# A change to a kernel

A Trainium2 kernel in raw Bass. Each change is traced through the code before it is run; then its result is given, and at the end why.

## The inputs

From the reference program:

~~~python
D_MODEL = 1024
BATCH = 1
SEQ = 512
DEPTH = 2
HEAD_DIM = 64
A_HEADS = 8
A_KV_HEADS = 2
B_HEADS = 8
B_KV_HEADS = 2
IDX_HEADS = 8
IDX_DIM = 64
WINDOW = 128
BLOCK = 128
TOPK_MAX = 256
ROPE_THETA = 10000.0
D_FF = ((-(-8 * D_MODEL // 3)) + 255) // 256 * 256
ALPHA = (2.0 * DEPTH) ** 0.25
BETA = (8.0 * DEPTH) ** -0.25
A_Q = A_HEADS * HEAD_DIM
A_KV = A_KV_HEADS * HEAD_DIM
B_Q = B_HEADS * HEAD_DIM
B_KV = B_KV_HEADS * HEAD_DIM
I_Q = IDX_HEADS * IDX_DIM
I_K = IDX_DIM
I_W = IDX_HEADS
_PIECES = [A_Q, A_KV, A_KV, B_Q, B_KV, B_KV, I_Q, I_K]
SPLITS = [int(v) for v in np.cumsum(_PIECES)]
D_IN = SPLITS[-1] + I_W
kernel_name = "hybrid_swa_sink_dsa_deepnorm_adaln"
_drawn_inputs = setup_inputs
def setup_inputs(seed: int = 0) -> dict:
    key = jax.random.key(seed)
    ks = jax.random.split(key, 20)
    f32 = jnp.float32
    nrm = lambda k, shape, s: jax.random.normal(k, shape, f32) * s
    x = nrm(ks[0], (BATCH, SEQ, D_MODEL), 1.0)
    c = nrm(ks[1], (BATCH, D_MODEL), 1.0)
    offset = jax.random.randint(ks[2], (BATCH, 1), 0, 1024, dtype=jnp.int32)
    positions = offset + jnp.arange(SEQ, dtype=jnp.int32)[None, :]
    w_ada = nrm(ks[3], (DEPTH, D_MODEL, 6 * D_MODEL), 0.5 * D_MODEL ** -0.5)
    b_ada = nrm(ks[4], (DEPTH, 6 * D_MODEL), 0.01)
    col_scale = np.ones((D_IN,), np.float32)
    col_scale[SPLITS[1]:SPLITS[2]] = BETA
    col_scale[SPLITS[4]:SPLITS[5]] = BETA
    w_in = nrm(ks[5], (DEPTH, D_MODEL, D_IN), D_MODEL ** -0.5) * jnp.asarray(col_scale)
    attn_sinks = nrm(ks[6], (DEPTH, A_HEADS), 1.0)
    g_a = 1.0 + nrm(ks[7], (DEPTH, A_Q), 0.02)
    g_b = 1.0 + nrm(ks[8], (DEPTH, B_Q), 0.02)
    w_o = nrm(ks[9], (DEPTH, A_Q + B_Q, D_MODEL), BETA * (A_Q + B_Q) ** -0.5)
    ln1_g = 1.0 + nrm(ks[10], (DEPTH, D_MODEL), 0.02)
    ln1_b = nrm(ks[11], (DEPTH, D_MODEL), 0.02)
    w_gate = nrm(ks[12], (DEPTH, D_MODEL, D_FF), D_MODEL ** -0.5)
    w_up = nrm(ks[13], (DEPTH, D_MODEL, D_FF), D_MODEL ** -0.5)
    w_down = nrm(ks[14], (DEPTH, D_FF, D_MODEL), BETA * D_FF ** -0.5)
    ln2_g = 1.0 + nrm(ks[15], (DEPTH, D_MODEL), 0.02)
    ln2_b = nrm(ks[16], (DEPTH, D_MODEL), 0.02)
    return {"x": x, "c": c, "positions": positions, "w_ada": w_ada, "b_ada": b_ada,
            "w_in": w_in, "attn_sinks": attn_sinks, "g_a": g_a, "g_b": g_b, "w_o": w_o,
            "ln1_g": ln1_g, "ln1_b": ln1_b, "w_gate": w_gate, "w_up": w_up, "w_down": w_down,
            "ln2_g": ln2_g, "ln2_b": ln2_b}
def setup_inputs(seed=0):
    import zlib
    import numpy as np
    out = dict(_drawn_inputs(seed))
    spreads = {}
    factors = {'attn_sinks': 4.013, 'g_a': 6.032, 'g_b': 5.72}
    for name, (base, spread) in spreads.items():
        noise = np.random.default_rng([zlib.crc32(name.encode()), seed]).standard_normal(out[name].shape)
        drawn = base * np.exp(spread * noise) if base else spread * noise
        out[name] = __import__('jax').numpy.asarray(drawn.astype(out[name].dtype))
    for name, factor in factors.items():
        out[name] = (out[name] * factor).astype(out[name].dtype)
    return out
~~~

## The kernel

This version passes the check below. Parts that the changes do not touch are left out, as marked.

~~~python
from contextlib import ExitStack
import numpy as np
import concourse.bass as bass
from concourse import mybir
F32 = mybir.dt.float32
F32R = mybir.dt.float32r
I32 = mybir.dt.int32
ALU = mybir.AluOpType
ACT = mybir.ActivationFunctionType
P = 128
D_MODEL, SEQ, DEPTH = 1024, 512, 2
HD = 64
HEADS = 8
KV_HEADS = 2
PAIRS = HEADS // KV_HEADS
TOPK = min(256, SEQ // 4)
D_FF = ((-(-8 * D_MODEL // 3)) + 255) // 256 * 256
ALPHA = (2.0 * DEPTH) ** 0.25
LN_EPS, RMS_EPS = 1e-5, 1e-6
ROPE_THETA = 10000.0
T = SEQ // P
KD = D_MODEL // P
HALF = D_MODEL // 2
FC = D_FF // P
FG = (12, FC - 12)
PW = 1024
CW = (512, 328, 512, 256, 512)
CK = (2, 2, 2, 4, 2)
CP = tuple(KD // k for k in CK)
C0P = tuple(sum(CP[:c]) for c in range(5))
WO_P = sum(CP)
GU_P = (WO_P + 8, WO_P + 8 + 2 * FG[0] + FG[0])
DN_P = (GU_P[0] + 2 * FG[0], GU_P[1] + 2 * FG[1])
NP = DN_P[1] + FG[1]
RING = 4
assert NP % RING == 0 and NP == 92 and D_MODEL == 1024 and SEQ == 512
PHASES = [(C0P[c], CP[c]) for c in range(5)] + [(WO_P, 4), (WO_P + 4, 4)]
for _g in range(2):
    PHASES += [(DN_P[_g], FG[_g] // 2), (DN_P[_g] + FG[_g] // 2, FG[_g] // 2)]
# ... lines 40 to 56 stand in the diff
NEG = -1.0e38
def keys_of(unit):
    kind, t = unit
    lo = max(t - 1, 0) * P if kind == "A" else 0
    return lo, (t + 1) * P
def build_trunk(nc, x, c_col, positions, inv_freq, weights, w_ada, b_ada, ln_col, ln_row, sinks, g_col, out):
    with ExitStack() as ctx:
        def sb(name, shape, dt=F32, on=ctx):
            return on.enter_context(nc.sbuf_tensor(name, shape, dt))
        def sem(name):
            return ctx.enter_context(nc.semaphore(name))
        bank = [ctx.enter_context(nc.psum_tensor(f"bank{i}", [P, 512], F32)) for i in range(8)]
        w_raw = sb("w_raw", [P, RING, PW])
        w_hi = sb("w_hi", [P, RING, PW], F32R)
        w_lo = sb("w_lo", [P, RING, PW], F32R)
        xs = sb("xs", [P, T, D_MODEL])
        hT_hi = sb("hT_hi", [P, KD, SEQ], F32R)
        hT_lo = sb("hT_lo", [P, KD, SEQ], F32R)
        scratch = sb("scratch", [P, PW])
# ... lines 76 to 82 left out
        band = sb("band", [P, 2 * P])
# ... lines 84 to 90 left out
        gcol = sb("gcol", [P, DEPTH, 2, 4])
        nsink = sb("nsink", [P, DEPTH, HEADS])
        stats = sb("stats", [P, T, 2, 6])
        mean_var = sb("mean_var", [P, T, 2])
# ... lines 95 to 100 stand in the diff
        recip = sb("recip", [P, 2, HEADS])
        top8 = sb("top8", [P, T, 8])
# ... lines 103 to 110 stand in the diff
            pT = sb("pT", [P, PT_RING, 512], on=att)
            y = sb("y", [P, 2, 512], on=att)
        rel = pq[:, 0]
        prob = pq[:, 1]
# ... lines 115 to 132 left out
        hi_ready = sem("hi_ready")
        lo_ready = sem("lo_ready")
        piece_used = sem("piece_used")
        tile_done = sem("tile_done")
        x_transposed = sem("x_transposed")
        coef_ready = sem("coef_ready")
        h_scaled_dve = sem("h_scaled_dve")
        h_scaled_act = sem("h_scaled_act")
# ... lines 141 to 146 stand in the diff
        idx_scored = sem("idx_scored")
        relu_done = sem("relu_done")
        idx_acc = sem("idx_acc")
# ... lines 150 to 155 left out
        pT_act = sem("pT_act")
        pT_dve = sem("pT_dve")
        av_done = sem("av_done")
        rs_asked = sem("rs_asked")
        rs_done = sem("rs_done")
        y_ready = sem("y_ready")
        y_transposed = sem("y_transposed")
        y_scaled = sem("y_scaled")
        yT_hi = sem("yT_hi")
        yT_lo = sem("yT_lo")
        z_done = sem("z_done")
        xhat_ready = sem("xhat_ready")
        affine_done = sem("affine_done")
# ... lines 169 to 180 left out
        rope_table = sem("rope_table")
        def converted(l, p):
# ... lines 183 to 188 stand in the diff
            if t < T - 1:
                eng.wait_ge(tile_done, l * 33 + 3 * q + t + 1)
            else:
                eng.wait_ge(piece_used, used(l, PHASES[q][0] + PHASES[q][1] - 1))
# ... lines 193 to 198 left out
        def at_chunk(l, c, t):
            return 20 * l + 4 * c + t + 1
        def at_head(l, u, h):
            return 64 * l + 8 * u + h + 1
        def at_unit(l, u):
            return 8 * l + u + 1
        def at_z(l, q, t):
            return 24 * l + 4 * (q - WO0) + t + 1
        def rs_index(l, r):
            return 16 * l + r
# ... lines 209 to 301 left out
        def _(pe):
            nc.tensor.sem_inc(piece_used, RING)
            def wait_piece(l, p):
                pe.wait_ge(hi_ready, converted(l, p))
                pe.wait_ge(lo_ready, converted(l, p))
            def split_product(dst, a_hi, a_lo, b_hi, b_lo, first, last):
                pe.matmul(dst, a_hi, b_hi, start=first, stop=False)
                pe.matmul(dst, a_hi, b_lo, start=False, stop=False)
                return pe.matmul(dst, a_lo, b_hi, start=False, stop=last)
# ... lines 311 to 374 left out
            def project_first(l):
                p0, n = PHASES[0]
                for pair in range(2):
                    for j in range(n):
# ... lines 379 to 381 left out
                        for t in (2 * pair, 2 * pair + 1):
# ... lines 383 to 386 left out
                            rows = slice(t * P, (t + 1) * P)
                            for kk in range(CK[0]):
                                k = j * CK[0] + kk
                                cols = slice(kk * CW[0], (kk + 1) * CW[0])
                                m = split_product(bank[BANKS[0] + t][:], hT_hi[:, k, rows], hT_lo[:, k, rows],
                                                  w_hi[:, s, cols], w_lo[:, s, cols], k == 0, k == KD - 1)
                            if t == T - 1:
                                m.then_inc(piece_used, 1)
                            elif j == n - 1:
                                m.then_inc(tile_done, 1)
                        if pair == 0 and j == 1:
                            transpose_x(2 * l, T - 1, 4)
            def project(l, c, j0, j1):
                def wait_tile(t):
                    if c == 1:
                        pe.wait_ge(h_scaled_dve, scaled_dve(2 * l, T - 1))
                        pe.wait_ge(h_scaled_act, at_tile(2 * l, T - 1))
# ... lines 404 to 410 stand in the diff
                elif c == 2:
# ... lines 412 to 421 stand in the diff
                m.then_inc(qk_transposed, 1)
            def index_scores(l):
                for i, t in enumerate(IDX_TILES):
                    for h in range(HEADS):
                        n = 24 * l + 8 * i + h
                        if i == 0 and h < 4:
                            pe.wait_ge(qk_ready, at_chunk(l, 1, T - 1))
# ... lines 429 to 431 left out
                        pe.matmul(bank[4 + h % 4][:, 0:(t + 1) * P], qT[g:g + HD, 0, h // 2, t * P:(t + 1) * P],
                                  kT[g:g + HD, 0, 0:(t + 1) * P], start=True, stop=True).then_inc(idx_scored, 1)
            def head_scores(l, u, h):
                kind, t = UNITS[u]
                lo, hi = keys_of(UNITS[u])
# ... lines 437 to 450 stand in the diff
                pe.wait_ge(probs, at_head(l, u, h))
                if before := back(u, h, 2):
                    wait_pT(pe, l, *before)
                n = 8 * u + h
                for b in range((hi - lo) // P):
# ... lines 456 to 458 left out
            def head_values(l, u, h):
                kind, t = UNITS[u]
                lo, hi = keys_of(UNITS[u])
                wait_pT(pe, l, u, h)
                if h == 0:
# ... lines 464 to 498 stand in the diff
                def wait_turn(j, i):
                    pe.wait_ge(hi_ready, i * 4 + converted(l, GU_P[g] + j))
                    pe.wait_ge(lo_ready, i * 4 + converted(l, GU_P[g] + j))
                    pe.wait_ge(gate_read if j % 2 == 0 else gu_ready, i * 2 + (gu_before(l, g) + j // 2 + 1))
                def product(j, cols):
# ... lines 504 to 573 left out
            for l in range(DEPTH):
# ... lines 575 to 582 left out
                project(l, 2, 2, 4)
                project(l, 3, 0, 2)
                for t in range(T):
# ... lines 586 to 592 stand in the diff
                    wait_pT(pe, l, 7, 6)
# ... lines 594 to 596 left out
                def wait_wo0(t):
                    pe.wait_ge(yT_lo, at_unit(l, 7))
# ... lines 599 to 613 left out
                for t in range(T):
                    finish_tile(l, WO1, t, hT_hi, hT_lo, wait_wo1)
                    if t == 0:
                        pe.wait_ge(z_done, at_z(l, WO0, T - 1))
# ... lines 618 to 626 left out
        def _(act):
            conv = [0]
            def convert(l, upto):
                while conv[0] < min(l * NP + upto, DEPTH * NP):
# ... lines 631 to 637 stand in the diff
                act.wait_ge(x_transposed, at_tile(stage, t))
# ... lines 639 to 641 left out
                if t == 0 and stage % 2 == 1:
                    act.wait_ge(yT_lo, at_unit(stage // 2, 7))
# ... lines 644 to 652 left out
                convert(stage // 2, upto)
                act.wait_ge(h_scaled_act, at_tile(stage, t))
                act.wait_ge(h_scaled_dve, scaled_dve(stage, t))
                nc.scalar.activation(hT_hi[:, :, t * P:(t + 1) * P],
                                     scratch[:].rearrange("p (k s) -> p k s", k=KD), ACT.Copy).then_inc(h_hi, 1)
            def evacuate(l, c, t):
                wait_phase(act, l, c, t)
                src = bank[BANKS[c] + t]
                if c in (0, 2, 4):
                    if c == 4:
                        act.wait_ge(idx_acc, 24 * (l + 1))
                    elif l > 0 and c == 0:
                        act.wait_ge(qk_transposed, at_chunk(l - 1, 4, t))
                    elif l > 0:
                        act.wait_ge(p_transposed, 64 * l)
                    nc.scalar.activation(pq[:, (c // 2) % 2, t, :], src[:], ACT.Copy).then_inc(proj_evac, 1)
                elif c == 1:
                    if l > 0:
                        act.wait_ge(qk_transposed, at_chunk(l - 1, 3, t))
                    for d in range(2):
# ... lines 673 to 684 stand in the diff
                    act.wait_ge(idx_scored, 24 * (l + 1))
                n = (4, 2, 4, 1, 4)[c]
                cols = slice(t * P, (t + 1) * P)
                if c in (1, 3):
                    dst = kT[:, 0:2, cols] if c == 1 else kT[:, 2:3, cols]
                else:
                    dst = qT[:, (c // 2) % 2, :, cols]
                nc.scalar.activation(dst, bank[qk_bank(c, t)][:, 0:n * P].rearrange("p (j s) -> p j s", j=n), ACT.Copy)\
                    .then_inc(qk_ready, 1)
            def relu(l, i, h):
                n = 24 * l + 8 * i + h
                act.wait_ge(idx_scored, n + 1)
                if 8 * i + h >= P_RING:
                    act.wait_ge(idx_acc, n - P_RING + 1)
# ... lines 699 to 703 left out
            def exponential(l, u, h):
                lo, hi = keys_of(UNITS[u])
# ... lines 706 to 708 left out
                nc.scalar.activation(p, p, ACT.Exp, scale=-1.0, bias=nmax[:, u % 2, h:h + 1],
                                     accum_out=rowsum[:, u % 2, h:h + 1]).then_inc(probs, 1)
            def copy_p(l, u, h):
                lo, hi = keys_of(UNITS[u])
                act.wait_ge(p_transposed, at_head(l, u, h))
                if before := back(u, h, PT_RING):
                    act.wait_ge(av_done, at_head(l, *before))
                nc.scalar.activation(pT[:, h % PT_RING, 0:hi - lo], bank[6 + h % 2][:, 0:hi - lo], ACT.Copy)\
                    .then_inc(pT_act, 1)
# ... lines 718 to 732 stand in the diff
                        if h == 7 and UNITS[u][0] == "A":
                            sink_weight(l, u)
                    if 0 <= i - LAG_T < 64:
# ... lines 736 to 749 stand in the diff
                s0 = slot(l, p0)
                with act.Fori(0, FG[g] // 2) as i:
                    for f in range(2):
                        act.wait_ge(piece_used, i * 4 + used(l, p0 + 2 * f))
                        nc.scalar.activation(silu_g[:, f, :], bank[GU_BANK[g] + 2 * f][:], ACT.Silu)\
                            .then_inc(gate_read, 1)
                        for j in (2 * f + 4, 2 * f + 5):
                            s = (s0 + j) % RING
                            act.wait_ge(raw_in[s], i * 16 + 16 * ((l * NP + p0 + j) // RING + 1))
                            act.wait_ge(piece_used, i * 4 + (l * NP + p0 + j + 1))
                            nc.scalar.activation(w_hi[:, s, :], w_raw[:, s, :], ACT.Copy).then_inc(hi_ready, 1)
# ... lines 761 to 777 left out
            for l in range(DEPTH):
# ... lines 779 to 794 left out
                for t in range(T):
                    evacuate(l, 3, t)
                convert(l, C0P[4] + 3)
                for t in range(T):
                    copy_qk(l, 2, t)
# ... lines 800 to 807 stand in the diff
                for t in range(2):
# ... lines 809 to 823 left out
        def _(dve):
# ... lines 825 to 827 left out
            def step(ins):
                steps[0] += 1
                ins.then_inc(dve_step, 1)
                dve.wait_ge(dve_step, steps[0])
            def convert(l, upto):
# ... lines 833 to 840 stand in the diff
                    n = g * KD + k
# ... lines 842 to 863 left out
            def h_coefficients(stage):
                l, second = stage // 2, stage % 2
                sh, sc = mod[:, 6 * l + 3 * second, :], mod[:, 6 * l + 3 * second + 1, :]
                nc.vector.scalar_tensor_tensor(out=hcoef[:, stage, 0, :], in0=sc, scalar=1.0,
                                               in1=lnc[:, stage, 0, :], op0=ALU.add, op1=ALU.mult)
                step(nc.vector.scalar_tensor_tensor(out=hcoef[:, stage, 1, :], in0=sc, scalar=1.0,
                                                    in1=lnc[:, stage, 1, :], op0=ALU.add, op1=ALU.mult))
                nc.vector.tensor_tensor(hcoef[:, stage, 1, :], hcoef[:, stage, 1, :], sh, ALU.add)\
                    .then_inc(coef_ready, 1)
                dve.wait_ge(coef_ready, stage + 1)
# ... lines 874 to 880 stand in the diff
                nc.vector.tensor_tensor(scratch[:].rearrange("p (k s) -> p k s", k=KD),
                                        ident[:].unsqueeze(1).to_broadcast([P, KD, P]),
                                        mod[:, g, :].unsqueeze(2).to_broadcast([P, KD, P]), ALU.mult)\
# ... lines 884 to 906 left out
            def rope(l, c, t):
# ... lines 908 to 921 left out
                nc.vector.tensor_tensor(v, a, b, ALU.add).then_inc(roped, 1)
            def add_index_head(l, i, h):
                t = IDX_TILES[i]
                w = (t + 1) * P
                n = 24 * l + 8 * i + h
# ... lines 927 to 937 stand in the diff
                    own = scores[:, SC_AT[t] + t * P:SC_AT[t] + w]
                    step(nc.vector.tensor_tensor(own, own, band[:, P:2 * P], ALU.add))
            def top_rounds(r0, r1):
                for r in range(r0, r1):
                    for t in IDX_TILES:
                        sc = scores[:, SC_AT[t]:SC_AT[t] + (t + 1) * P]
                        steps[0] += 1
                        if r > 0:
                            dve.wait_ge(dve_step, steps[0] - 3)
                        nc.vector.max(top8[:, t, :], sc).then_inc(dve_step, 1)
                    for t in IDX_TILES:
                        sc = scores[:, SC_AT[t]:SC_AT[t] + (t + 1) * P]
                        steps[0] += 1
                        dve.wait_ge(dve_step, steps[0] - 3)
                        nc.vector.match_replace(out=sc, in_to_replace=top8[:, t, :], in_values=sc, imm_value=TAKEN)\
# ... lines 953 to 960 stand in the diff
                n = 8 * u + h
                dve.wait_ge(scored, at_head(l, u, h))
                if n >= P_RING:
                    dve.wait_ge(p_transposed, at_head(l, u, h) - P_RING)
                else:
                    dve.wait_ge(qk_transposed, at_chunk(l, 2, T - 1))
                if h == 0 and u >= 2:
                    dve.wait_ge(probs, at_head(l, u - 2, 7))
                if kind == "A":
# ... lines 970 to 978 stand in the diff
                lo, hi = keys_of(UNITS[u])
                dve.wait_ge(p_transposed, at_head(l, u, h))
                if before := back(u, h, PT_RING):
                    dve.wait_ge(av_done, at_head(l, *before))
                nc.vector.tensor_copy(pT[:, h % PT_RING, 0:hi - lo], bank[6 + h % 2][:, 0:hi - lo]).then_inc(pT_dve, 1)
# ... lines 984 to 987 left out
            def norm_y(l, u):
                kind, t = UNITS[u]
# ... lines 990 to 992 left out
                if kind == "A":
                    dve.wait_ge(sink_exp, 4 * l + u + 1)
                    step(nc.vector.tensor_tensor(es[:, b, :], rowsum[:, b, :], es[:, b, :], ALU.add))
                    total = es[:, b, :]
                step(nc.vector.reciprocal(recip[:, b, :], total))
# ... lines 998 to 1037 stand in the diff
                cols = slice(half * HALF, (half + 1) * HALF)
                wait_phase(dve, l, q, t)
                nc.vector.tensor_tensor(ztmp[:], bank[BANKS[q] + t][:], gt_row[:, cols], ALU.mult)\
# ... lines 1041 to 1045 left out
                if q in (WO0, WO1, DN10, DN11):
                    steps[0] += 1
                    nc.vector.bn_stats(stats[:, t, half, :], xs[:, t, cols]).then_inc(dve_step, 1)
# ... lines 1049 to 1133 left out
            def rope_signs():
# ... lines 1135 to 1137 left out
                nc.vector.tensor_scalar(sin_t[:, :, 0:32], s, -1.0, None, ALU.mult)
                nc.vector.tensor_copy(sin_t[:, :, 32:64], s)
# ... lines 1140 to 1175 stand in the diff
                s0 = slot(l, p0)
                with_ada = (l, g) == (0, 0)
                def low_half(i, j):
                    s = (s0 + j) % RING
                    dve.wait_ge(hi_ready, i * 4 + converted(l, p0 + j))
                    nc.vector.tensor_tensor(w_lo[:, s, :], w_raw[:, s, :], w_hi[:, s, :].bitcast(F32),
                                            ALU.subtract).then_inc(lo_ready, 1)
# ... lines 1183 to 1235 left out
            for l in range(DEPTH):
# ... lines 1237 to 1252 left out
                convert(l, C0P[2] + 2)
                for t in range(T):
                    rope(l, 1, t)
                convert(l, C0P[2] + 3)
# ... lines 1257 to 1265 stand in the diff
                convert(l, C0P[4] + 1)
                for t in range(T):
                    rope(l, 2, t)
# ... lines 1269 to 1278 stand in the diff
                    take_mod(3, 4)
                gate_diagonal(l, 0)
# ... lines 1281 to 1345 left out
        cols = slice(half * HALF, (half + 1) * HALF)
# ... lines 1347 to 1377 left out
    rows = np.stack([np.stack([g, b]) for l in range(DEPTH)
                     for g, b in ((ln1_g[l], ln1_b[l]), (ln2_g[l], ln2_b[l]))])
    before = np.concatenate([np.stack([one, zero])[None], rows[:-1]])
# ... lines 1381 to 1403 left out
~~~

## The check

Each version is built for the chip and then run in the instruction-level simulator with its race detector on. The run must end, and the outputs must be finite and agree with the reference within bounds. A version can fail by a data race, a semaphore race, a deadlock, NaN or inf, wrong values, a read of memory that it has not written, or a refusal by the build. The simulator fills memory that was never written with NaN and refuses most reads of bytes that still belong to an earlier tile.

## Change 1, to the kernel above

~~~diff
--- before.py
+++ after.py
@@ -40,17 +40,23 @@
 WO0, WO1, DN00, DN01, DN10, DN11 = range(5, 11)
 BANKS = {0: 0, 1: 4, 2: 0, 3: 0, 4: 0, WO0: 0, WO1: 4, DN00: 0, DN01: 4, DN10: 4, DN11: 0}
 GU_BANK = (4, 0)
-UNITS = [("A", t) for t in range(T)] + [("B", 0), ("B", 3), ("B", 2), ("B", 1)]
+UNITS = [("A", t) for t in range(T)] + [("B", 0), ("B", 1), ("B", 3), ("B", 2)]
 IDX_TILES = (3, 2, 1)
-SC_AT = (0, 128, 384, 768)
-SC_W = 1280
+SC_AT = (None, 0, 256, 640)
+SC_W = 1152
 P_RING = 4
-S_BANKS = (3, 4, 5)
+S_BANKS = (3, 4)
+QB_BANK = 5
 PT_RING = 4
 DVE_HEADS = (3, 7)
 LAG_T, LAG_V = 3, 5
-ROPE_AT, QB_AT = (1, 3, 5, 7), (5, 7, 9, 11)
-LAG_NORM, LAG_SCALE, LAG_Y, LAG_GAIN, LAG_HI, LAG_LO = 6, 7, 9, 10, 11, 12
+LAG_NORM, LAG_ROOT, LAG_SCALE, LAG_Y, LAG_SPLIT = 6, 7, 8, 9, 10
+QB_STEPS = tuple(1 + 7 * n // 3 for n in range(T * CP[4]))
+ROPE_AT = tuple(QB_STEPS[CP[4] * t + CP[4] - 1] + 2 for t in range(T))
+QB_AT = tuple(r + 3 for r in ROPE_AT)
+WO_AT = (42, 47, 52, 57)
+MASKS_AT = 40
+EARLY_ROUNDS = 5
 SH1, SC1, GT1, SH2, SC2, GT2 = range(6)
 TAKEN = -3.3e38
 CUT = -3.1e38
@@ -95,6 +101,7 @@
         rs_in = sb("rs_in", [P, 32])
         rs_out = sb("rs_out", [P, 32])
         minus_half = sb("minus_half", [P, 1])
+        mean_sq = sb("mean_sq", [P, 2, 1])
         rowsum = sb("rowsum", [P, 2, HEADS])
         nmax = sb("nmax", [P, 2, HEADS])
         es = sb("es", [P, 2, HEADS])
@@ -103,8 +110,9 @@
         with ExitStack() as att:
             pq = sb("pq", [P, 2, T, 512], on=att)
             pk = sb("pk", [P, T, 256], on=att)
-            v_b = sb("v_b", [P, T, P + HEADS], on=att)
-            v_a = sb("v_a", [P, T, P], on=att)
+            v_b = sb("v_b", [P, T, P + HD], on=att)
+            v_a = sb("v_a", [P, T, P + HD], on=att)
+            wi = sb("wi", [P, T, HEADS], on=att)
             qT = sb("qT", [P, 2, PAIRS, SEQ], on=att)
             kT = sb("kT", [P, 3, SEQ], on=att)
             scores = sb("scores", [P, SC_W], on=att)
@@ -141,6 +149,8 @@
         h_hi = sem("h_hi")
         h_lo = sem("h_lo")
         proj_evac = sem("proj_evac")
+        y_normed = sem("y_normed")
+        y_squared = sem("y_squared")
         roped = sem("roped")
         qk_transposed = sem("qk_transposed")
         qk_ready = sem("qk_ready")
@@ -183,6 +193,10 @@
             return l * NP + p + 1
         def used(l, p):
             return RING + l * NP + p + 1
+        def gained(p):
+            l, j = p // NP, (p % NP - WO_P) % 4
+            return [(slice(kk * 512, (kk + 1) * 512), gcol[:, l, j // 2, (2 * j + kk) % 4:(2 * j + kk) % 4 + 1])
+                    for kk in range(2)]
         def slot(l, p):
             return (l * NP + p) % RING
         def wait_phase(eng, l, q, t):
@@ -404,7 +418,16 @@
                     else:
                         pe.wait_ge(proj_evac, at_chunk(l, (None, None, 0, 2, 3)[c], t))
                 accumulate(l, c, j0, j1, hT_hi, hT_lo, CK[c], CW[c], wait_tile)
-            def transpose_qk(l, c, t):
+            def wait_bank2(l, before):
+                kind, n = before
+                if kind == "y":
+                    pe.wait_ge(yT_hi, at_unit(l, n))
+                    pe.wait_ge(yT_lo, at_unit(l, n))
+                elif kind == "qb":
+                    pe.wait_ge(qk_ready, at_chunk(l, 4, n))
+                else:
+                    pe.wait_ge(proj_evac, at_chunk(l, 3, T - 1))
+            def transpose_qk(l, c, t, before=None):
                 pe.wait_ge(roped, at_chunk(l, c, t))
                 if c == 0:
                     pe.wait_ge(proj_evac, at_chunk(l, 1, t))
@@ -412,10 +435,8 @@
                     pe.wait_ge(relu_done, 24 * (l + 1))
                 elif c < 4:
                     pe.wait_ge(qk_ready, at_chunk(l, c - 1, t))
-                elif t == 0:
-                    pe.wait_ge(proj_evac, at_chunk(l, 4, 2))
-                else:
-                    pe.wait_ge(qk_ready, at_chunk(l, 4, t - 1))
+                else:
+                    wait_bank2(l, before)
                 for j in range((4, 2, 4, 1, 4)[c]):
                     src = pk[:, t, j * P:(j + 1) * P] if c in (1, 3) else pq[:, (c // 2) % 2, t, j * P:(j + 1) * P]
                     m = pe.transpose(bank[qk_bank(c, t)][:, j * P:(j + 1) * P], src, ident[:])
@@ -437,14 +458,14 @@
                 n = 8 * u + h
                 if n < len(S_BANKS):
                     pe.wait_ge(qk_ready, at_chunk(l, 3, T - 1))
-                    pe.wait_ge(proj_evac, at_chunk(l, 4, T - 1))
+                    pe.wait_ge(proj_evac, at_chunk(l, 3, T - 1))
                 else:
                     pe.wait_ge(masked, at_head(l, u, h) - len(S_BANKS))
-                if (u, h) == (4, 0):
-                    pe.wait_ge(qk_ready, at_chunk(l, 4, T - 1))
+                if kind == "B" and h == 0:
+                    pe.wait_ge(qk_ready, at_chunk(l, 4, t))
                 g = 64 * (h % 2)
                 q, k = (1, 2) if kind == "A" else (0, 1)
-                pe.matmul(bank[S_BANKS[n % 3]][:, 0:hi - lo], qT[g:g + HD, q, h // 2, t * P:(t + 1) * P],
+                pe.matmul(bank[S_BANKS[n % len(S_BANKS)]][:, 0:hi - lo], qT[g:g + HD, q, h // 2, t * P:(t + 1) * P],
                           kT[g:g + HD, k, lo:hi], start=True, stop=True).then_inc(scored, 1)
             def transpose_p(l, u, h):
                 lo, hi = keys_of(UNITS[u])
@@ -464,35 +485,55 @@
                     if u >= 2:
                         pe.wait_ge(y_ready, at_unit(l, u - 2))
                     else:
-                        pe.wait_ge(proj_evac, at_chunk(l, 4, T - 1))
+                        pe.wait_ge(proj_evac, at_chunk(l, 3, T - 1))
                 v = v_a if kind == "A" else v_b
                 g = 64 * (h % 2)
                 nb = (hi - lo) // P
+                w = P if h < HEADS - 1 else HD
                 for b in range(nb):
-                    m = pe.matmul(bank[u % 2][:, h * HD:(h + 1) * HD], pT[:, h % PT_RING, b * P:(b + 1) * P],
-                                  v[:, lo // P + b, g:g + HD], start=b == 0, stop=b == nb - 1)
+                    m = pe.matmul(bank[u % 2][:, h * HD:h * HD + w], pT[:, h % PT_RING, b * P:(b + 1) * P],
+                                  v[:, lo // P + b, g:g + w], start=b == 0, stop=b == nb - 1)
                 m.then_inc(av_done, 1)
-            def transpose_y(l, u):
+            def transpose_y(l, u, before):
                 pe.wait_ge(y_ready, at_unit(l, u))
-                if u == 0:
-                    pe.wait_ge(qk_ready, at_chunk(l, 4, T - 1))
-                else:
-                    pe.wait_ge(y_scaled, at_unit(l, u - 1))
+                wait_bank2(l, before)
                 for j in range(4):
                     m = pe.transpose(bank[2][:, j * P:(j + 1) * P], y[:, u % 2, j * P:(j + 1) * P], ident[:])
                 m.then_inc(y_transposed, 1)
+            def project_qb(l, t, j):
+                p = PHASES[4][0] + j
+                if t == 0:
+                    wait_piece(l, p)
+                if j == 0 and t > 0:
+                    pe.wait_ge(proj_evac, at_chunk(l, 4, t - 1))
+                rows = slice(t * P, (t + 1) * P)
+                s = slot(l, p)
+                for kk in range(CK[4]):
+                    k = j * CK[4] + kk
+                    cols = slice(kk * CW[4], (kk + 1) * CW[4])
+                    m = split_product(bank[QB_BANK][:], hT_hi[:, k, rows], hT_lo[:, k, rows],
+                                      w_hi[:, s, cols], w_lo[:, s, cols], k == 0, k == KD - 1)
+                if t == T - 1:
+                    m.then_inc(piece_used, 1)
+                elif j == CP[4] - 1:
+                    m.then_inc(tile_done, 1)
             def attention(l):
+                in_bank2 = ("chunk", 3)
                 for i in range(64 + LAG_Y):
                     if i < 64:
                         head_scores(l, i // 8, i % 8)
                     if 0 <= i - LAG_T < 64:
                         transpose_p(l, (i - LAG_T) // 8, (i - LAG_T) % 8)
+                    if i in QB_STEPS:
+                        project_qb(l, QB_STEPS.index(i) // CP[4], QB_STEPS.index(i) % CP[4])
                     if 0 <= i - LAG_V < 64:
                         head_values(l, (i - LAG_V) // 8, (i - LAG_V) % 8)
                     if i in QB_AT:
-                        transpose_qk(l, 4, QB_AT.index(i))
+                        transpose_qk(l, 4, QB_AT.index(i), in_bank2)
+                        in_bank2 = ("qb", QB_AT.index(i))
                     if (i - LAG_Y) % 8 == 7 and i > LAG_Y:
-                        transpose_y(l, (i - LAG_Y) // 8)
+                        transpose_y(l, (i - LAG_Y) // 8, in_bank2)
+                        in_bank2 = ("y", (i - LAG_Y) // 8)
             def gate_up(l, g):
                 s0 = slot(l, GU_P[g])
                 b0 = GU_BANK[g]
@@ -586,7 +627,6 @@
                     transpose_qk(l, 2, t)
                 for t in range(T):
                     transpose_qk(l, 3, t)
-                project(l, 4, 0, 4)
                 attention(l)
                 if l == 0:
                     pe.wait_ge(masked, at_head(l, 7, 7))
@@ -631,7 +671,13 @@
                     p = conv[0]
                     act.wait_ge(raw_in[p % RING], 16 * (p // RING + 1))
                     act.wait_ge(piece_used, p + 1)
-                    nc.scalar.activation(w_hi[:, p % RING, :], w_raw[:, p % RING, :], ACT.Copy).then_inc(hi_ready, 1)
+                    if WO_P <= p % NP < WO_P + 8:
+                        for cols, gain in gained(p):
+                            m = nc.scalar.activation(w_hi[:, p % RING, cols], w_raw[:, p % RING, cols], ACT.Copy,
+                                                     scale=gain)
+                    else:
+                        m = nc.scalar.activation(w_hi[:, p % RING, :], w_raw[:, p % RING, :], ACT.Copy)
+                    m.then_inc(hi_ready, 1)
                     conv[0] += 1
             def build_h(stage, t, b0, upto):
                 act.wait_ge(coef_ready, stage + 1)
@@ -673,12 +719,14 @@
                         nc.scalar.activation(pk[:, t, d * HD:(d + 1) * HD], src[:, 0:HD], ACT.Copy)
                     nc.scalar.activation(pk[:, t, P:2 * P], src[:, HD:HD + P], ACT.Copy)
                     nc.scalar.activation(v_b[:, t, 0:P], src[:, HD + P:HD + 2 * P], ACT.Copy)
-                    nc.scalar.activation(v_b[:, t, P:P + HEADS], src[:, HD + 2 * P:HD + 2 * P + HEADS], ACT.Copy,
+                    nc.scalar.activation(v_b[:, t, P:P + HD], src[:, HD + P:2 * HD + P], ACT.Copy)
+                    nc.scalar.activation(wi[:, t, :], src[:, HD + 2 * P:HD + 2 * P + HEADS], ACT.Copy,
                                          scale=HEADS ** -0.5 * HD ** -0.5).then_inc(proj_evac, 1)
                 else:
                     act.wait_ge(qk_transposed, at_chunk(l, 1, t))
                     nc.scalar.activation(pk[:, t, 0:P], src[:, 0:P], ACT.Copy)
-                    nc.scalar.activation(v_a[:, t, :], src[:, P:2 * P], ACT.Copy).then_inc(proj_evac, 1)
+                    nc.scalar.activation(v_a[:, t, 0:P], src[:, P:2 * P], ACT.Copy)
+                    nc.scalar.activation(v_a[:, t, P:P + HD], src[:, P:P + HD], ACT.Copy).then_inc(proj_evac, 1)
             def copy_qk(l, c, t):
                 act.wait_ge(qk_transposed, at_chunk(l, c, t))
                 if c == 4 and t == 0:
@@ -718,15 +766,24 @@
             def sink_weight(l, u):
                 act.wait_ge(sink_diff, 4 * l + u + 1)
                 nc.scalar.activation(es[:, u % 2, :], es[:, u % 2, :], ACT.Exp).then_inc(sink_exp, 1)
+            def square_y(l, u):
+                act.wait_ge(y_normed, at_unit(l, u))
+                nc.scalar.activation(bank[u % 2][:], y[:, u % 2, :], ACT.Square, scale=512 ** -0.5,
+                                     accum_out=mean_sq[:, u % 2, :]).then_inc(y_squared, 1)
+            def scale_y(l, u):
+                n = rs_index(l, u)
+                act.wait_ge(rs_done, n + 1)
+                act.wait_ge(y_squared, at_unit(l, u))
+                nc.scalar.activation(y[:, u % 2, :], y[:, u % 2, :], ACT.Copy, scale=rs_out[:, n:n + 1])\
+                    .then_inc(y_ready, 1)
             def split_y(l, u):
                 kind, t = UNITS[u]
-                act.wait_ge(y_scaled, at_unit(l, u))
+                act.wait_ge(y_transposed, at_unit(l, u))
                 k0 = 0 if kind == "A" else 4
                 nc.scalar.activation(hT_hi[:, k0:k0 + 4, t * P:(t + 1) * P],
-                                     scratch[:, (u % 2) * 512:(u % 2 + 1) * 512].rearrange("p (k s) -> p k s", k=4),
-                                     ACT.Copy).then_inc(yT_hi, 1)
+                                     bank[2][:].rearrange("p (k s) -> p k s", k=4), ACT.Copy).then_inc(yT_hi, 1)
             def attention(l):
-                for i in range(64 + LAG_HI):
+                for i in range(64 + LAG_SPLIT):
                     if i < 64:
                         exponential(l, i // 8, i % 8)
                         u, h = i // 8, i % 8
@@ -736,14 +793,15 @@
                         u, h = (i - LAG_T) // 8, (i - LAG_T) % 8
                         if not on_dve(u, h):
                             copy_p(l, u, h)
+                    if i - 1 in QB_STEPS[CP[4] - 1::CP[4]]:
+                        evacuate(l, 4, QB_STEPS.index(i - 1) // CP[4])
                     if i in QB_AT:
                         copy_qk(l, 4, QB_AT.index(i))
-                    if (i - LAG_HI) % 8 == 7 and i > LAG_HI:
-                        split_y(l, (i - LAG_HI) // 8)
-                    if i == 40:
-                        convert(l, WO_P + 2)
-                    if i == 56:
-                        convert(l, WO_P + 4)
+                    for lag, part in ((LAG_NORM, square_y), (LAG_SCALE, scale_y), (LAG_SPLIT, split_y)):
+                        if (i - lag) % 8 == 7 and i > lag:
+                            part(l, (i - lag) // 8)
+                    if i in WO_AT:
+                        convert(l, WO_P + WO_AT.index(i) + 1)
             def feed(l, g):
                 p0 = GU_P[g]
                 f0 = gu_before(l, g)
@@ -800,8 +858,6 @@
                 for t in range(T):
                     copy_qk(l, 3, t)
                 convert(l, C0P[4] + 4)
-                for t in range(T):
-                    evacuate(l, 4, t)
                 attention(l)
                 for t in range(T):
                     convert(l, WO_P + 4 + t + 1)
@@ -833,8 +889,16 @@
                 while conv[0] < min(l * NP + upto, DEPTH * NP):
                     p = conv[0]
                     dve.wait_ge(hi_ready, p + 1)
-                    nc.vector.tensor_tensor(w_lo[:, p % RING, :], w_raw[:, p % RING, :],
-                                            w_hi[:, p % RING, :].bitcast(F32), ALU.subtract).then_inc(lo_ready, 1)
+                    if WO_P <= p % NP < WO_P + 8:
+                        for cols, gain in gained(p):
+                            m = nc.vector.scalar_tensor_tensor(out=w_lo[:, p % RING, cols],
+                                                               in0=w_raw[:, p % RING, cols], scalar=gain,
+                                                               in1=w_hi[:, p % RING, cols].bitcast(F32),
+                                                               op0=ALU.mult, op1=ALU.subtract)
+                    else:
+                        m = nc.vector.tensor_tensor(w_lo[:, p % RING, :], w_raw[:, p % RING, :],
+                                                    w_hi[:, p % RING, :].bitcast(F32), ALU.subtract)
+                    m.then_inc(lo_ready, 1)
                     conv[0] += 1
             def ada_group(g, k0=0, k1=KD):
                 for k in range(k0, k1):
@@ -874,7 +938,7 @@
             def gate_diagonal(l, which):
                 g = 6 * l + (GT1, GT2)[which]
                 if which == 0:
-                    dve.wait_ge(yT_lo, at_unit(l, 7))
+                    dve.wait_ge(roped, at_chunk(l, 4, T - 1))
                 else:
                     dve.wait_ge(h_lo, at_tile(2 * l + 1, T - 1))
                 step(nc.vector.tensor_scalar(mod[:, g, :], mod[:, g, :], 1.0, None, ALU.add))
@@ -927,11 +991,11 @@
                 dve.wait_ge(relu_done, n + 1)
                 part = rel[:, (8 * i + h) % P_RING, 0:w]
                 sc = scores[:, SC_AT[t]:SC_AT[t] + w]
-                wi = v_b[:, t, P + h:P + h + 1]
+                weight = wi[:, t, h:h + 1]
                 if h == 0:
-                    nc.vector.tensor_scalar(sc, part, wi, None, ALU.mult).then_inc(idx_acc, 1)
-                else:
-                    nc.vector.scalar_tensor_tensor(out=sc, in0=part, scalar=wi, in1=sc, op0=ALU.mult, op1=ALU.add)\
+                    nc.vector.tensor_scalar(sc, part, weight, None, ALU.mult).then_inc(idx_acc, 1)
+                else:
+                    nc.vector.scalar_tensor_tensor(out=sc, in0=part, scalar=weight, in1=sc, op0=ALU.mult, op1=ALU.add)\
                         .then_inc(idx_acc, 1)
                 dve.wait_ge(idx_acc, n + 1)
                 if h == HEADS - 1:
@@ -953,8 +1017,7 @@
                             .then_inc(dve_step, 1)
             def top_masks():
                 dve.wait_ge(dve_step, steps[0])
-                nc.vector.tensor_copy(scores[:, 0:P], band[:, P:2 * P])
-                step(nc.vector.tensor_scalar(scores[:, P:SC_W], scores[:, P:SC_W], CUT, NEG, ALU.is_gt, ALU.mult))
+                step(nc.vector.tensor_scalar(scores[:], scores[:], CUT, NEG, ALU.is_gt, ALU.mult))
             def mask_scores(l, u, h):
                 kind, t = UNITS[u]
                 lo, hi = keys_of(UNITS[u])
@@ -970,9 +1033,9 @@
                     mask = band[:] if t > 0 else band[:, P:2 * P]
                     start = nsink[:, l, h:h + 1]
                 else:
-                    mask = scores[:, SC_AT[t]:SC_AT[t] + hi - lo]
+                    mask = scores[:, SC_AT[t]:SC_AT[t] + hi - lo] if t > 0 else band[:, P:2 * P]
                     start = 3.0e38
-                nc.vector.tensor_tensor_reduce(out=prob[:, n % P_RING, 0:hi - lo], in0=bank[S_BANKS[n % 3]][:, 0:hi - lo],
+                nc.vector.tensor_tensor_reduce(out=prob[:, n % P_RING, 0:hi - lo], in0=bank[S_BANKS[n % len(S_BANKS)]][:, 0:hi - lo],
                                                in1=mask, scale=-(HD ** -0.5), scalar=start, op0=ALU.add,
                                                op1=ALU.min, accum_out=nmax[:, u % 2, h:h + 1]).then_inc(masked, 1)
             def copy_p(l, u, h):
@@ -998,40 +1061,21 @@
                 dve.wait_ge(av_done, at_head(l, u, 7))
                 if u >= 2:
                     dve.wait_ge(y_transposed, at_unit(l, u - 2))
-                step(nc.vector.tensor_tensor(y[:, b, :].rearrange("p (h d) -> p h d", h=HEADS),
-                                             bank[b][:].rearrange("p (h d) -> p h d", h=HEADS),
-                                             recip[:, b, :].unsqueeze(2).to_broadcast([P, HEADS, HD]), ALU.mult))
-                if u >= 2:
-                    dve.wait_ge(yT_hi, at_unit(l, u - 2))
-                    dve.wait_ge(yT_lo, at_unit(l, u - 2))
-                else:
-                    dve.wait_ge(roped, at_chunk(l, 4, T - 1))
+                nc.vector.tensor_tensor(y[:, b, :].rearrange("p (h d) -> p h d", h=HEADS),
+                                        bank[b][:].rearrange("p (h d) -> p h d", h=HEADS),
+                                        recip[:, b, :].unsqueeze(2).to_broadcast([P, HEADS, HD]), ALU.mult)\
+                    .then_inc(y_normed, 1)
+            def ask_root(l, u):
                 n = rs_index(l, u)
-                step(nc.vector.tensor_tensor_reduce(out=scratch[:, b * 512:(b + 1) * 512], in0=y[:, b, :],
-                                                    in1=y[:, b, :], scale=1.0, scalar=0.0, op0=ALU.mult,
-                                                    op1=ALU.add, accum_out=mean_var[:, 0, 0:1]))
-                nc.vector.tensor_scalar(rs_in[:, n:n + 1], mean_var[:, 0, 0:1], 1.0 / 512, RMS_EPS, ALU.mult,
-                                        ALU.add).then_inc(rs_asked, 1)
-            def scale_y(l, u):
-                n = rs_index(l, u)
-                dve.wait_ge(rs_done, n + 1)
-                nc.vector.tensor_scalar(y[:, u % 2, :], y[:, u % 2, :], rs_out[:, n:n + 1], None, ALU.mult)\
-                    .then_inc(y_ready, 1)
-            def gain_y(l, u):
-                kind, _ = UNITS[u]
-                g = gcol[:, l, 0 if kind == "A" else 1, :]
-                dve.wait_ge(y_transposed, at_unit(l, u))
-                dst = scratch[:, (u % 2) * 512:(u % 2 + 1) * 512].rearrange("p (k s) -> p k s", k=4)
-                nc.vector.tensor_tensor(dst, bank[2][:].rearrange("p (k s) -> p k s", k=4),
-                                        g.unsqueeze(2).to_broadcast([P, 4, P]), ALU.mult).then_inc(y_scaled, 1)
+                dve.wait_ge(y_squared, at_unit(l, u))
+                nc.vector.tensor_scalar(rs_in[:, n:n + 1], mean_sq[:, u % 2, :], RMS_EPS, None, ALU.add)\
+                    .then_inc(rs_asked, 1)
             def split_y(l, u):
                 kind, t = UNITS[u]
                 k0 = 0 if kind == "A" else 4
                 dve.wait_ge(yT_hi, at_unit(l, u))
                 cols = slice(t * P, (t + 1) * P)
-                nc.vector.tensor_tensor(hT_lo[:, k0:k0 + 4, cols],
-                                        scratch[:, (u % 2) * 512:(u % 2 + 1) * 512]
-                                        .rearrange("p (k s) -> p k s", k=4),
+                nc.vector.tensor_tensor(hT_lo[:, k0:k0 + 4, cols], bank[2][:].rearrange("p (k s) -> p k s", k=4),
                                         hT_hi[:, k0:k0 + 4, cols].bitcast(F32), ALU.subtract).then_inc(yT_lo, 1)
             def residual(l, q, t, first):
                 half = (q - WO0) % 2
@@ -1140,36 +1184,30 @@
                 nc.vector.tensor_copy(cos_t[:, :, 0:32], c)
                 step(nc.vector.tensor_copy(cos_t[:, :, 32:64], c))
             def attention(l):
-                rounds = TOPK // 8
-                done = [9]
-                def rounds_to(n):
-                    top_rounds(done[0], n)
-                    done[0] = n
-                for i in range(64 + LAG_LO):
+                done = EARLY_ROUNDS
+                for i in range(64 + LAG_SPLIT):
                     if i < 64:
                         u, h = i // 8, i % 8
-                        if i == 32:
-                            rounds_to(rounds)
-                            top_masks()
                         mask_scores(l, u, h)
                         if h == 7 and UNITS[u][0] == "A":
                             sink_difference(l, u)
-                        if i % 4 == 3 and 8 <= i < 32:
-                            rounds_to(9 + (i - 3) // 4)
+                    if i < MASKS_AT:
+                        upto = EARLY_ROUNDS + (TOPK // 8 - EARLY_ROUNDS) * (i + 1) // MASKS_AT
+                        top_rounds(done, upto)
+                        done = upto
+                        if i == MASKS_AT - 1:
+                            top_masks()
                     if 0 <= i - LAG_T < 64:
                         u, h = (i - LAG_T) // 8, (i - LAG_T) % 8
                         if on_dve(u, h):
                             copy_p(l, u, h)
                     if i in ROPE_AT:
                         rope(l, 4, ROPE_AT.index(i))
-                    for lag, part in ((LAG_NORM, norm_y), (LAG_SCALE, scale_y), (LAG_GAIN, gain_y),
-                                      (LAG_LO, split_y)):
+                    for lag, part in ((LAG_NORM, norm_y), (LAG_ROOT, ask_root), (LAG_SPLIT, split_y)):
                         if (i - lag) % 8 == 7 and i > lag:
                             part(l, (i - lag) // 8)
-                    if i == 40:
-                        convert(l, WO_P + 2)
-                    if i == 56:
-                        convert(l, WO_P + 4)
+                    if i in WO_AT:
+                        convert(l, WO_P + WO_AT.index(i) + 1)
             def feed(l, g):
                 p0 = GU_P[g]
                 f0 = gu_before(l, g)
@@ -1257,9 +1295,9 @@
                 for i in range(len(IDX_TILES)):
                     for h in range(HEADS):
                         add_index_head(l, i, h)
+                convert(l, C0P[3])
                 if l == 0:
                     ada_group(3, 4, KD)
-                convert(l, C0P[3])
                 top_rounds(0, 1)
                 convert(l, C0P[3] + 1)
                 top_rounds(1, 2)
@@ -1269,10 +1307,9 @@
                 convert(l, C0P[4] + 2)
                 for t in range(T):
                     rope(l, 3, t)
-                convert(l, C0P[4] + 3)
-                top_rounds(2, 4)
+                top_rounds(2, 3)
                 convert(l, C0P[4] + 4)
-                top_rounds(4, 9)
+                top_rounds(3, EARLY_ROUNDS)
                 attention(l)
                 if l == 0:
                     take_mod(2, 7)
~~~

### Trace

1. Hunks in order.
   - Constants: `UNITS` reordered, `SC_AT`/`SC_W` shrunk, `S_BANKS = (3, 4)`, `QB_BANK = 5`, new lags and step lists. `BANKS` stays as context, with `4: 0`.
   - Buffers: `mean_sq` and `wi` added, `v_b` and `v_a` now 192 wide.
   - Semaphores: `y_normed`, `y_squared`. Helper: `gained`.
   - PE: `wait_bank2`, `transpose_qk` with `before`, two score banks, 128-wide value products, `transpose_y`, `project_qb` into bank 5, `project(l, 4, 0, 4)` removed.
   - ACT: scaled convert, value copies, `square_y`, `scale_y`, `split_y` from bank 2, and `evacuate(l, 4, ...)` moved into `attention`.
   - DVE: scaled low half, `gate_diagonal` wait, `wi` weights, masks, `ask_root`, new order of top rounds, moved convert.

2. Step lists. `1 + 7 * n // 3` gives 1,3,5,8, 10,12,15,17, 19,22,24,26, 29,31,33,36. Tile ends are 8,17,26,36. ACT evacuates at 9,18,27,37. `ROPE_AT` is 10,19,28,38 and `QB_AT` is 13,22,31,41.

3. Scores. Tile widths 256, 384 and 512 sit at 0, 256 and 640, ending at 1152 = `SC_W`. Tile 0 uses `band`. Rounds reach 32 at i = 39, when the masks are made. Unit 5 is ("B",1), whose first `mask_scores` is i = 40. The mask is ready in time on the same queue, closed by `step`.

4. Value products. Head h writes columns 64h to 64h+127, and head 7 only 448:512. Heads 1, 3 and 5 read `v[..., 64:192]`. The third 64 columns are written from `src[:, HD+P:2*HD+P]` in `v_b` and `src[:, P:P+HD]` in `v_a`. The surplus half is overwritten by the next head's `start=True`, which the Trainium skill's PSUM page describes as clearing bits and overwriting. Completed earlier columns keep their data, so this is sound. `wi` is written on ACT before the relus whose `relu_done` DVE awaits.

5. Gains. Piece j of a WO half holds k = 2j and 2j+1. j = 0 gives A columns 0,1; j = 2 gives k = 4,5, hence B columns 0,1. High and low halves both use raw times gain, so they agree. The load wait for `gcol` is in unprinted lines and is not judged.

6. `project_qb` destination. It writes `bank[QB_BANK][:]`, bank 5, free of scores now that n % 2 picks 3 or 4. At l = 0, t = 0, step 8 issues j = 3 and increments `tile_done`. Who reads it? ACT at i = 9 calls `evacuate(l, 4, 0)`. That body has `src = bank[BANKS[c] + t]`, with `BANKS[4]` = 0, so it reads bank 0. For t = 1, 2, 3 it reads banks 1, 2, 3. No hunk alters either line, so bank 5 is never read by the evacuation.

7. What is in bank 0 at that moment? PE `head_values` for unit 0 writes `bank[u % 2]` = bank 0 from i = 5 (head 0) to i = 12 (head 7). At i = 9 it writes head 4, columns 256:384, and at i = 10 head 5. ACT's i = 9 has passed `copy_p(0, 6)`, whose `p_transposed` puts it after PE's i = 9 `transpose_p`. Head 3's product precedes that on PE, but head 4's follows it.

8. Does any wait order the ACT read against head 4's write? `head_values` waits `wait_pT(pe, l, 0, 4)`, and only at h = 0 the wait `proj_evac >= at_chunk(l, 3, T - 1)` = 16. The evacuation of chunk 4 increments `proj_evac` to 17, which PE first awaits at `j == 0 and t > 0`, step 10, after head 4's product at i = 9. On the ACT side, `wait_phase` rests on `tile_done` from step 8, before head 4, and the chunk branch waits for `idx_acc`; neither waits for `av_done`. Nothing orders PE's write of bank 0 columns 256:384 with ACT's full-bank read. The Trainium skill's PSUM page also says two engines on one bank and quadrant at once collide. This is a race from the first layer on.

9. Bank 2 later. PE transposes y0 at 16, y1 at 24, y2 at 32, y3 at 40, and q tiles at 13, 22, 31, 41. At 41 `in_bank2` is ("y", 3), so PE waits `yT_hi >= 4`. ACT at 41 first runs `copy_qk(l, 4, 3)`, which waits `qk_transposed >= 20`, the increment PE holds back. Only afterwards comes `split_y(l, 3)`, since (41 - 10) % 8 = 7 and 31 // 8 = 3. Splits 0, 1, 2 ran at 17, 25, 33, so `yT_hi` is 3. The two queues wait on each other for ever at step 41.

10. Earlier bank 2 turns. q1 at 22 follows y0's split at 17, q2 at 31 follows y1's split at 25, and y2 at 32 needs `copy_qk` at 31. These advance.

11. Normalisation. DVE reads bank u % 2, then increments `y_normed`. ACT's `square_y` overwrites the bank after that wait, and `scale_y` follows `y_squared`. Unit u + 2 waits `y_ready`, so bank reuse is closed. `mean_sq[:, u % 2]` is read by `ask_root` before the root that `scale_y` awaits, which closes its reuse as well.

12. Weighing. Two faults are structural: the evacuation of bank 0 instead of bank 5 at step 9, unordered with the value products, and the cyclic wait at step 41. The first is met 32 steps earlier and lacks an ordering edge on every schedule, so the race detector should report it before the queues stall. Were it not reported, the hang would follow. The forecast is a data race on a PSUM bank.

Verdict before the run: it fails with a data race (chance of passing: 2 in 100).

### Result

The version failed with a data race.

~~~text
PsumBankConflict: PSUM bank conflict (core 0): Activation READ(bank0) and the earlier PE WRITE(bank0) both use PSUM bank 0, partitions 0-31, and nothing orders them: the earlier instruction is PE instruction #546 and engine Activation is only synchronized with PE instructions through #545.
Prior Instruction I-1089 :  PE Matmult wait:S[pT_act]>=5 out=[dt.float32@bank0_set+256:[[512, 128], [1, 128]]] in=[dt.float32@v_a_set:[[768, 128], [1, 128]], dt.float32@pT_set:[[2048, 128], [1, 128]]] start_tensor_calc=True stop_tensor_calc=True tile_size=(128, 128) tile_position=(0, 0)  update:S[av_done]++1
Current Instruction I-6231 : ACT Activation wait:S[idx_acc]>=24 out=[dt.float32@pq_set:[[4096, 128], [1, 512]]] in=[dt.float32@bank0_set:[[512, 128], [1, 512]], 0, 1, 0] func=ActivationFunctionType.Copy  update:S[proj_evac]++1
~~~

## Trying a fix

Steps 6 to 8 found it: I-6231 is `evacuate(l, 4, 0)` reading bank 0 through `src`; I-1089, PE #546, writes head 4's columns at 256. A repair must make `src` name `QB_BANK`. Step 9's cyclic wait is hidden behind it; `QB_AT` one step later puts `split_y(l, 3)` first.

~~~diff
--- before.py
+++ after.py
@@ -54,5 +54,5 @@
 QB_STEPS = tuple(1 + 7 * n // 3 for n in range(T * CP[4]))
 ROPE_AT = tuple(QB_STEPS[CP[4] * t + CP[4] - 1] + 2 for t in range(T))
-QB_AT = tuple(r + 3 for r in ROPE_AT)
+QB_AT = tuple(r + 4 for r in ROPE_AT)
 WO_AT = (42, 47, 52, 57)
 MASKS_AT = 40
@@ -704,5 +704,5 @@
             def evacuate(l, c, t):
                 wait_phase(act, l, c, t)
-                src = bank[BANKS[c] + t]
+                src = bank[QB_BANK] if c == 4 else bank[BANKS[c] + t]
                 if c in (0, 2, 4):
                     if c == 4:
~~~

Bank 5 is read after `tile_done` or `piece_used`, and the next tile waits for `proj_evac`. `QB_AT` becomes 14, 23, 32, 42: y3 is split at 41, and at 32 the q tile precedes y2 on PE while its copy needs no later step. Tile 3 is ready before unit 6 at 48. The remaining risk is in left-out lines, chiefly whether ACT waits for the `gcol` load before `gained` is used. It is likely covered, so passing is favoured. Chance of passing: 76 in 100.

The patched version passed the check.

The run confirms that both edits together leave no reported race or hang; neither was run alone, so the need for the `QB_AT` edit is unproven by run, and the patched version was not run on a chip. The patch cures the fault and keeps bank 5. It gives up one step of lead for the four `QB_AT` transposes and copies. By the code, ACT's `split_y` placed ahead of `copy_qk` would serve in place of the `QB_AT` edit. The `gcol` remark was a guess at left-out lines.

## Why change 1 failed

A bank and quadrant may be read only behind a wait, an explicit drain or a barrier that covers its own writer. `wait_phase` covers the projection, which now fills `bank[QB_BANK]`, and not the value products that PE issues after it. In the old kernel the projection filled banks 0 to 3, and `head_values` waited for `at_chunk(l, 4, T - 1)` before its first write.

Two in-order queues also need every wait to point at work that the other can reach first; step 41 broke that.

A chip could be harmed: the Trainium skill's PSUM page says two engines in one bank and quadrant at once collide and reads return wrong data. By the code, even an ordered read of bank 0 would fetch attention values, not Q (not run).

The trace in hindsight. The forecast of a data race on a PSUM bank was right, for the real cause. Steps 6 to 8 decided it.

Step 3 is false in "Rounds reach 32 at i = 39": `TOPK` is min(256, 128) = 128, so `TOPK // 8` is 16 and the rounds end at 16. The mask timing it drew from this still holds.

Step 9's second fault, the cyclic wait at step 41, recounts correctly but was never reached. In the patched version the last Q tile is transposed and copied at step 42, after the split of y3 at 41. The hang itself was not run.

Step 5 left the `gcol` load wait open; the passing run reported nothing there. Step 8's reading of `wait_phase` is borne out by its printed body, which waits for `tile_done` when `t < T - 1`.

To carry over. When a product moves to another PSUM bank, look up the bank expression in its evacuation as well as in its matmul, and check which waits separate the old bank's new writer from that read.
